# A change to a kernel

A Trainium2 kernel in raw Bass. Each change is traced through the code before it is run; then its result is given, and at the end why.

## The inputs

From the reference program:

~~~python
D_MODEL = 1024
BATCH = 1
SEQ = 256
DEPTH = 1
DEC_BATCH = 8
DEC_SEQ = 8
PAST_LEN = 2048
PAGE_SIZE = 128
MIX_WIDTH = D_MODEL
RET_WIDTH = MIX_WIDTH // 2
RET_HEADS = 4
RET_HEAD_DIM = RET_WIDTH // RET_HEADS
MLSTM_WIDTH = MIX_WIDTH - RET_WIDTH
MLSTM_HEADS = 4
MLSTM_HEAD_DIM = MLSTM_WIDTH // MLSTM_HEADS
CONV_WIDTH = 4
CHUNK = 128
ROPE_BASE = 10000.0
N_EXPERTS = 32
TOP_K = 4
D_FF = D_MODEL
SWIGLU_LIMIT = 7.0
SWIGLU_ALPHA = 1.702
EXPERT_BLOCK = 128
N_MOD = 6
EPS = 1e-6
PROJ_SIZES = (RET_WIDTH, RET_WIDTH, RET_WIDTH, RET_WIDTH, 2 * MLSTM_WIDTH, MLSTM_WIDTH, MLSTM_WIDTH, MLSTM_HEADS, MLSTM_HEADS)
PROJ_COLS = sum(PROJ_SIZES)
kernel_name = 'hybrid_retention_mlstm_moe_step'
_drawn_inputs = setup_inputs
def setup_inputs(seed: int = 0) -> dict:
    key = jax.random.key(seed)
    ks = iter(jax.random.split(key, 32))
    f32 = jnp.float32
    def nrm(shape, scale):
        return jax.random.normal(next(ks), shape, f32) * scale
    return {
        'x_prompt': nrm((BATCH, SEQ, D_MODEL), 1.0),
        'x_sample': nrm((DEC_BATCH, DEC_SEQ, D_MODEL), 1.0),
        'c_prompt': nrm((BATCH, D_MODEL), 1.0),
        'c_sample': nrm((DEC_BATCH, D_MODEL), 1.0),
        'state_ret': nrm((DEPTH, DEC_BATCH, RET_HEADS, RET_HEAD_DIM, RET_HEAD_DIM), 0.5),
        'state_mlstm_c': nrm((DEPTH, DEC_BATCH, MLSTM_HEADS, MLSTM_HEAD_DIM, MLSTM_HEAD_DIM), 0.5),
        'state_mlstm_n': nrm((DEPTH, DEC_BATCH, MLSTM_HEADS, MLSTM_HEAD_DIM), 0.5),
        'state_mlstm_m': nrm((DEPTH, DEC_BATCH, MLSTM_HEADS), 1.0),
        'state_conv': nrm((DEPTH, DEC_BATCH, CONV_WIDTH - 1, 2 * MLSTM_WIDTH), 1.0),
        'w_mod': nrm((DEPTH, D_MODEL, N_MOD * D_MODEL), 0.5 * D_MODEL ** -0.5),
        'b_mod': nrm((DEPTH, N_MOD * D_MODEL), 0.02),
        'g_mix': 1.0 + nrm((DEPTH, D_MODEL), 0.02),
        'g_ffn': 1.0 + nrm((DEPTH, D_MODEL), 0.02),
        'w_in': nrm((DEPTH, D_MODEL, PROJ_COLS), D_MODEL ** -0.5),
        'b_igate': nrm((DEPTH, MLSTM_HEADS), 0.1),
        'b_fgate': jnp.linspace(3.0, 6.0, MLSTM_HEADS, dtype=f32)[None, :] + nrm((DEPTH, MLSTM_HEADS), 0.1),
        'w_conv': nrm((DEPTH, CONV_WIDTH, 2 * MLSTM_WIDTH), CONV_WIDTH ** -0.5),
        'b_conv': nrm((DEPTH, 2 * MLSTM_WIDTH), 0.02),
        'g_ret': 1.0 + nrm((DEPTH, RET_HEADS, RET_HEAD_DIM), 0.02),
        'g_mlstm': 1.0 + nrm((DEPTH, MLSTM_HEADS, MLSTM_HEAD_DIM), 0.02),
        'w_out': nrm((DEPTH, MIX_WIDTH, D_MODEL), MIX_WIDTH ** -0.5),
        'w_router': nrm((DEPTH, D_MODEL, N_EXPERTS), D_MODEL ** -0.5),
        'b_router': nrm((DEPTH, N_EXPERTS), 0.01),
        'w_up': nrm((DEPTH, N_EXPERTS, D_MODEL, 2 * D_FF), D_MODEL ** -0.5),
        'b_up': nrm((DEPTH, N_EXPERTS, 2 * D_FF), 0.02),
        'w_down': nrm((DEPTH, N_EXPERTS, D_FF, D_MODEL), D_FF ** -0.5),
        'b_down': nrm((DEPTH, N_EXPERTS, D_MODEL), 0.02),
        'g_final': 1.0 + nrm((D_MODEL,), 0.02),
    }
def setup_inputs(seed=0):
    import zlib
    import numpy as np
    out = dict(_drawn_inputs(seed))
    spreads = {}
    factors = {'g_ffn': 3.414,
     'g_ret': 7.69,
     'g_mlstm': 8.0,
     'b_router': 5.831,
     'b_up': 8.0,
     'b_down': 33.583,
     'g_final': 9.349}
    for name, (base, spread) in spreads.items():
        noise = np.random.default_rng([zlib.crc32(name.encode()), seed]).standard_normal(out[name].shape)
        drawn = base * np.exp(spread * noise) if base else spread * noise
        out[name] = __import__('jax').numpy.asarray(drawn.astype(out[name].dtype))
    for name, factor in factors.items():
        out[name] = (out[name] * factor).astype(out[name].dtype)
    return out
~~~

## The kernel

This version passes the check below. Parts that the changes do not touch are left out, as marked.

~~~python
import numpy as np
import concourse.bass as bass
from concourse import mybir
from contextlib import ExitStack
D = 1024
KD = D // 128
SEQ, NSEQ, TS = 256, 8, 8
NTOK = SEQ + NSEQ * TS
NT = 3
ROWS = [128, 128, 64]
H = 4
HD = 128
NE = 32
# ... lines 14 to 17 left out
BIG_BLOCK = 128
SIZES = (32, 64, 96, 128)
ROUNDS = -(-NTOK // BIG_BLOCK)
SLOT = 4096
def log_gamma():
    return np.log1p(-np.exp2(-5.0 - np.arange(H, dtype=np.float32))).astype(np.float32)
def constant_tables():
# ... lines 25 to 53 left out
    t["slots"] = np.tile(np.arange(1, ROUNDS * 128 + 1, dtype=f), (128, 1))
# ... lines 55 to 57 left out
def gate_selectors():
    s = np.zeros((128, 4, NTOK), np.float32)
    cond = np.concatenate([np.zeros(SEQ, int), 1 + np.arange(NSEQ * TS) // TS])
    for t in range(4):
        s[32 * t + cond, t, np.arange(NTOK)] = 1
    return s.reshape(128, 4 * NTOK)
def build(nc, a):
    F32, BF, I32, U32 = mybir.dt.float32, mybir.dt.bfloat16, mybir.dt.int32, mybir.dt.uint32
    ALU, ACT, AX = mybir.AluOpType, mybir.ActivationFunctionType, mybir.AxisListType
    X = AX.X
# ... lines 68 to 70 left out
    with ctx:
        WORDS = 53200
        mem = ctx.enter_context(nc.sbuf_tensor("mem", [128, WORDS], F32))
        psum = ctx.enter_context(nc.psum_tensor("psum", [128, 8, 512], F32))
        def at(off, *shape):
            n = int(np.prod(shape))
            assert off + n <= WORDS, (off, shape)
            v = mem[:, off:off + n]
            if len(shape) == 1:
                return v
            names = "abcd"[:len(shape)]
            return v.rearrange(f"p ({' '.join(names)}) -> p {' '.join(names)}",
                               **{k: s for k, s in zip(names, shape)})
        def at_bf(off, *shape):
            n = int(np.prod(shape))
            v = mem[:, off:off + n // 2].bitcast(BF)
# ... lines 87 to 93 left out
        cursor = [6 * SLOT]
        def take(n):
            o = cursor[0]
            cursor[0] += n
            assert cursor[0] <= WORDS, cursor[0]
            return o
        const_off = {}
        C0 = cursor[0]
        for k, v in tabs.items():
            const_off[k] = take(v.shape[1])
        CW = cursor[0] - C0
# ... lines 105 to 109 left out
        cT_off = take(KD * 32)
        cT = at(cT_off, KD, 32)
        P = at_bf(cT_off, NT, 128); bsel = at_bf(cT_off + 192, 128)
        parT = at(take(KD * 32), KD, 32)
        coefA_off = take(KD * 9)
        coefA = at(coefA_off, KD, 9)
        tri_bf = at_bf(coefA_off, 128)
        coefF = at(take(KD * 9), KD, 9)
        stat = at(take(160), 160)
        gt = {k: at(take(NT * H), NT, H) for k in
              ("ipre", "fpre", "fabs", "b", "g", "M", "mt", "mprev", "wint", "expm", "wk", "btot", "mlast")}
        igf = at(take(16), 16)
        m0all = at(take(32), NSEQ, H)
        m0tok = at(take(4), 4)
        cdec = at(take(64), 2, 32)
        nT = at(take(64), 2, 32)
        wg_off = take(KD * 8)
        wg = at(wg_off, KD, 8)
        ones_bf = at_bf(wg_off, 128)
        wr = at(take(KD * NE), KD, NE)
        selS = at(take(4 * 64), 4, 64)
        pos = at(take(NT * 33), NT, 33)
# ... lines 132 to 140 stand in the diff
        idx8 = mem[:, cursor[0]:cursor[0] + 24].bitcast(U32).rearrange("p (t k) -> p t k", t=NT)
        take(24)
        idxf = at(take(24), NT, 8)
        nmax = at(take(4), 4)
        logit = at(take(96), NT, 32)
        pexp = at(take(96), NT, 32)
        ss = at(take(12), 12)
        halves = at(take(4), 4)
        rs = at(take(8), 8)
        B0 = cursor[0]
        o = B0
        hT = at(o, KD, NTOK)
        comb = at(o + 1532, H, HD + 1)
        nrm = at(o + 2048, H, 128)
        xg = at(o, KD, 128)
        Pg = at(o + 1024, NT, 128); G = at(o + 1408, NTOK)
        o += KD * NTOK
        modr = at(o, 12, 128)
        yd = at(o, 2, 512)
        gateA_p = at(o, D); gateA_s = at(o + D, 512)
        o += 1536
        modT = at(o, 48, 9); o += 432
        rk = at(o, NT, 512); rv = at(o + 1536, NT, 512); yfin = at(o, NT, D); prow = at(o + 1536, D)
        acc = yfin; o += 3072
        mo = at(o, NT, 512); rg = at(o + 1536, NT, 512); xin = at(o, NT, D)
        h2p = at_bf(o, 3, NT, D); o += 3072
        rq = at(o, NT, 512); crow = at(o, D); o += 1536
        gateF_p = at(o, D); gateF_s = at(o + D, D)
        gnorm = at(o + 2 * D, 512)
# ... lines 170 to 172 left out
        qkT = at(o, KD, NTOK); o += KD * NTOK
        rT = at(o, KD, NTOK); xnT = rT; o += KD * NTOK
        x2 = at(o5, NT, D)
        lgT = at(o5 + 6144, NTOK)
# ... lines 177 to 179 left out
        actT = at(o5 + 6144, KD, 128); bparts = at_bf(o5 + 7168, 3 * D)
# ... lines 181 to 190 left out
        vmask0 = at(o, NSEQ, HD); convrow = at(o, D); lgTm = at(o, NTOK); o += 1024
# ... lines 192 to 210 left out
        def S(name):
            if name not in sems:
                sems[name] = ctx.enter_context(nc.semaphore(name))
            return sems[name]
        loaded = [S(f"slot{c}_loaded") for c in range(6)]
        used = [S(f"slot{c}_used") for c in range(6)]
        UP, DOWN = 8, 4
        PIECES = UP + DOWN
# ... lines 219 to 222 left out
        def by_size(eng, count, f):
            if count is None:
                f(SIZES[3])
                return
            with eng.If(count <= SIZES[1]):
                with eng.If(count <= SIZES[0]):
                    f(SIZES[0])
                with eng.Else():
                    f(SIZES[1])
                eng.nop()
            with eng.Else():
                with eng.If(count <= SIZES[2]):
                    f(SIZES[2])
                with eng.Else():
                    f(SIZES[3])
                eng.nop()
        def flat(bank0, n):
            return psum[:, bank0:bank0 + -(-n // 512), :].rearrange("p b n -> p (b n)")[:, 0:n]
        def rows_of(t):
            return flat(2 if t < 2 else 6, D)
        def chained(eng, name):
            n = [0]
            def step(ins):
                n[0] += 1
                ins.then_inc(S(name), 1)
                eng.wait_ge(S(name), n[0])
# ... lines 249 to 289 left out
        def _(sp):
            sp.dma_start(crow[0:1, :], a["c_prompt"]).then_inc(S("c_in"), 16)
            sp.dma_start(crow[1:9, :], a["c_sample"]).then_inc(S("c_in"), 16)
            sp.dma_start(ident, a["tables"][:, 0:128]).then_inc(S("tables_in"), 16)
            for n in range(3):
                sp.dma_start(slot8(n), chunk_source(CH[n])).then_inc(loaded[n], 16)
            sp.dma_start(xin[:, 0:2, :], a["x_prompt"][0].rearrange("(t p) d -> p t d", p=128)).then_inc(S("x_in"), 16)
            sp.dma_start(xin[0:64, 2, :], a["x_sample"].rearrange("b t d -> (b t) d")).then_inc(S("x_in"), 16)
            for n in range(3, NCH):
                if n == 6:
                    sp.dma_start(at(C0 + 128, CW - 128), a["tables"][:, 128:CW]).then_inc(S("more_tables_in"), 16)
                    selectors = a["selectors"].rearrange("p (u t) -> p u t", u=4)
                    sp.dma_start(selP, selectors[:, :, 0:128]).then_inc(S("sel_in"), 16)
                    sp.dma_start(selS, selectors[:, :, SEQ:NTOK]).then_inc(S("sel_in"), 16)
                if n >= 4:
                    sp.wait_ge(used[n % 4], n // 4)
                sp.dma_start(slot8(n % 4), chunk_source(CH[n])).then_inc(loaded[n % 4], 16)
            def load_state(i):
                src = a["state_mlstm_c"] if i >= H else a["state_ret"]
                sp.dma_start(S0(i)[:, :, 0:HD], src[0][:, i % H].rearrange("b d e -> d b e"))\
                    .then_inc(S(f"S0_in{i}"), 16)
            for c in (2, 3):
                sp.wait_ge(used[c], USES[c])
            for i in range(2, 2 * H):
                load_state(i)
            sp.wait_ge(S("mod_biased"), 12)
            sp.wait_ge(S("projected"), Q["gateA_s"] + 1)
            load_state(0)
            load_state(1)
            def expert_piece(e, c):
                if c < UP:
                    src = a["w_up"][0][e, 128 * c:128 * c + 128, :]
                    dst = piece_slot(c, 2 * D)
                else:
                    src = a["w_down"][0][e, 256 * (c - UP):256 * (c - UP) + 256, :].rearrange("(p h) n -> p h n", h=2)
                    dst = piece_slot(c, 2, D)
                sp.dma_start(dst, src).then_inc(piece_in[c], 16)
            for i in range(2 * H):
                sp.wait_ge(S("carriedS"), i + 1)
                dst = a["c_s"] if i >= H else a["ret_s"]
                sp.dma_start(dst[0][:, i % H].rearrange("b d e -> d b e"), S0(i)[:, :, 0:HD]).then_inc(S("S0_out"), 16)
            sp.wait_ge(S("S0_out"), 16 * 2 * H)
            for c in (2, 3, 4, 5, 0, 1):
                if c < 4:
                    sp.wait_ge(used[c], USES[c])
                elif c == 5:
                    sp.wait_ge(S("y_ready"), len(GROUPS))
                    sp.wait_ge(S("state_out"), 16 * STORES)
                expert_piece(0, 2 * c)
                expert_piece(0, 2 * c + 1)
            with sp.Fori(1, NE) as e:
                for c in range(PIECES):
# ... lines 342 to 348 stand in the diff
                        for c in range(PIECES):
                            sp.wait_ge(piece_done[c], r * NE + e)
                            expert_piece(e, c)
            with sp.Else():
                sp.nop()
            sp.wait_ge(S("y_out"), 16 * 2)
            sp.wait_ge(S("state_out"), 16 * STORES)
        @block.tensor
        def _(pe):
            def bank_free(q):
                if q >= BANKS:
                    pe.wait_ge(S("evacuated"), q - BANKS + 1)
            def take_chunk(n):
                pe.wait_ge(loaded[n % 4], 16 * (n // 4 + 1))
                return slot8(n % 4)
            pe.wait_ge(S("tables_in"), 16)
# ... lines 365 to 453 left out
            for n in range(4, 20):
# ... lines 455 to 461 left out
                if name.startswith("mqk"):
                    for m in range(4):
                        q = Q[f"{name}_{m}"]
                        bank_free(q)
                        for k in range(KD):
                            last = pe.matmul(psum[:, q % BANKS, 0:NTOK], w[:, k, 128 * m:128 * m + 128], hT[:, k, :],
# ... lines 468 to 495 left out
                if name == "mqk1":
# ... lines 497 to 499 left out
                    for k in range(KD):
                        last = pe.matmul(psum[0:8, q % BANKS, 0:NTOK], wg[:, k, :], hT[:, k, :],
# ... lines 502 to 529 left out
                if name == "rv":
                    for h in range(2 * H):
                        src = (rq, rk)[h // H]
# ... lines 533 to 535 left out
                        for t in range(NT):
                            last = pe.transpose(psum[:, q % BANKS, tok(t)],
                                                src[0:ROWS[t], t, 128 * (h % H):128 * (h % H) + 128],
# ... lines 539 to 544 left out
            def scores(g):
                kind, t = GROUPS[g]
                n = ROWS[t]
                src = qkT if kind else rT
                if g >= 2:
                    pe.wait_ge(S("sT_ready"), g - 1)
                for h in range(H):
                    last = pe.matmul(psum[0:n, score_bank(g), n * h:n * h + n], src[:, H + h, tok(t)],
                                     src[:, h, tok(t)], start=True, stop=True)
                last.then_inc(S("scored"), 1)
            scores(0)
            for g, (kind, t) in enumerate(GROUPS):
                n = ROWS[t]
                w = HD + kind
                src = qkT if kind else rT
# ... lines 560 to 571 left out
                if t < 2:
                    if t == 1:
                        pe.wait_ge(S("carried"), kind + 1)
                        for h in range(H):
                            last = pe.matmul(psum[0:n, 3 + h // 2, 129 * (h % 2):129 * (h % 2) + w],
                                             src[:, h, tok(t)], Cst[:, kind, h, 0:w], start=True, stop=True)
# ... lines 578 to 643 left out
            def turn_normed(t):
# ... lines 645 to 648 left out
                for k in range(KD):
                    last = pe.transpose(flat(0, D)[:, 128 * k:128 * k + n], yfin[0:n, t, 128 * k:128 * k + 128],
# ... lines 651 to 733 left out
            def gather(i, count):
# ... lines 735 to 740 left out
                                                 h2p[:, part, t, 128 * k:128 * k + 128], P[:, t, 0:slots],
                                                 start=(part == 0 and t == 0), stop=(part == 2 and t == NT - 1))
                    last.then_inc(S("gathered"), 1)
                if count is None:
                    products(128)
                    return
                with pe.If(count <= 64):
                    products(64)
                with pe.Else():
                    products(128)
            def up_products(slots, weights):
                if slots in (32, 96):
                    w = weights.rearrange("p (l n) -> p l n", l=2)
                    return [(psum[32 * q:32 * q + 32, g, :], slice(32 * g, 32 * g + 32), w[:, :, 256 * q:256 * q + 256])
                            for g in range(slots // 32) for q in range(4)]
                if slots == 64:
                    return [(psum[64 * q:64 * q + 64, lin, :], slice(0, 64),
# ... lines 758 to 769 stand in the diff
                last.then_inc(S("up_done"), 1)
            def turn_activations(it, slots):
                pe.wait_ge(S("act_ready"), it + 1)
                for j in range(KD * slots // 128):
                    last = pe.transpose(flat(0, D)[:, 128 * j:128 * j + 128],
                                        gt_.rearrange("p u (w i h) -> p u w h i", w=2, h=2)[:, j // 4, j // 2 % 2, j % 2, :],
                                        ident)
                last.then_inc(S("act_turned"), 1)
            def down(it, slots):
                tiles = 1 if slots == 96 else 128 // slots
                pieces = KD // tiles
                for u in range(2):
                    pe.matmul(psum[0:slots, 6 + u, :], bsel[:, 0:slots],
                              bparts[:, 2 * D + 512 * u:2 * D + 512 * u + 512], start=True, stop=False)
                pe.wait_ge(S("actT_ready"), it + 1)
                last = [None] * DOWN
                for j in range(pieces):
                    for u in range(2):
                        for q in range(tiles):
                            piece = q * pieces + j
                            c = piece // 2
                            if slots == 96:
                                turned = actT.rearrange("p j s -> p (j s)")[:, 0:8 * slots] \
                                    .rearrange("p (j s) -> p j s", j=KD)[:, piece, :]
                            else:
                                turned = actT[:, j, slots * q:slots * q + slots]
                            if last[c] is None:
                                pe.wait_ge(piece_in[UP + c], 16 * (it + 1))
                            last[c] = pe.matmul(psum[slots * q:slots * q + slots, 6 + u, :], turned,
                                                piece_slot(UP + c, 2, D)[:, piece % 2, 512 * u:512 * u + 512],
                                                start=(j == 0 and q > 0), stop=(j == pieces - 1))
                for c in range(DOWN):
# ... lines 802 to 808 stand in the diff
                ig = r * (NE + 1) + e
# ... lines 810 to 839 stand in the diff
            with pe.Fori(0, NE) as e:
# ... lines 841 to 855 stand in the diff
                             (prow[5:6, :], a["g_mix"]), (prow[6:7, :], a["g_ffn"]),
                             (prow[7:31, :], a["state_conv"][0].rearrange("b j n -> (b j) n"))):
                act.dma_start(dst, src).then_inc(S("params_in"), 16)
            act.dma_start(nrow[0:32, :], a["state_mlstm_n"][0].rearrange("b h d -> (b h) d")).then_inc(S("nstate_in"), 16)
            act.wait_ge(S("c_in"), 32)
            act.activation(crow[0:9, :], crow[0:9, :], ACT.Silu).then_inc(S("c_silu"), 1)
            def bank(q, n=128):
                return psum[0:n, q % BANKS, :]
            def evac(name, pairs):
                act.wait_ge(S("projected"), Q[name] + 1)
                for dst, src in pairs[:-1]:
                    act.copy(dst, src)
                act.copy(*pairs[-1]).then_inc(S("evacuated"), 1)
            def bq(name):
                return Q[name] % BANKS
            act.wait_ge(S("zeroed"), 1)
            evac("c", [(cT[:, :, 0:9], psum[:, 0, 0:256].rearrange("p (k c) -> p k c", k=KD)[:, :, 0:9])])
            for t in range(4):
                src = a["b_mod"][0].rearrange("(n t j) -> t n j", t=4, j=128)[t]
                act.dma_start(bmod[32 * t:32 * t + 32, :, :], src.partition_broadcast(32)).then_inc(S("bmod_in"), 16)
# ... lines 876 to 885 left out
            def evac_modT(n):
                src = psum[:, bq(f"modT{n}"), 0:128].rearrange("p (t c) -> p t c", t=4)[:, :, 0:9]
                evac(f"modT{n}", [(modT[:, 4 * n:4 * n + 4, :], src)])
# ... lines 889 to 891 left out
            junk = at(o5, D)
# ... lines 893 to 903 left out
            for k in range(KD):
                evac(f"xnT{k}", [(xnT[:, k, :], psum[:, bq(f"xnT{k}"), 0:NTOK])])
# ... lines 906 to 919 left out
            for n in range(4, 20):
# ... lines 921 to 923 left out
                elif name.startswith("mqk"):
                    for m in range(4):
                        k = 4 * int(name[3:]) + m
                        p = psum[:, bq(f"{name}_{m}"), :]
                        evac(f"{name}_{m}", [(xpp[:, k, 3:], p[:, 0:SEQ]),
                                             (xps[:, k, :, 3:], p[:, SEQ:NTOK].rearrange("p (b t) -> p b t", b=NSEQ))])
                else:
                    for t in range(NT):
# ... lines 932 to 938 left out
                        if t < 2:
                            src = psum[:, b, :]
                            if name == "mv":
                                src = src.rearrange("p (h e) -> p h e", h=4)
                            evac(f"{name}_{t}", [(dst(128, 0, 512), src)])
                        else:
                            pairs = []
                            for u in range(2):
                                src = psum[64 * u:64 * u + 64, b, 0:256]
                                if name == "mv":
                                    src = src.rearrange("p (h e) -> p h e", h=2)
                                pairs.append((dst(64, 256 * u, 256 * u + 256), src))
                            evac(f"{name}_{t}", pairs)
                if name == "mqk1":
                    evac("gates", [(lgTm[0:8, :], psum[0:8, bq("gates"), 0:NTOK])])
# ... lines 954 to 968 left out
                if name == "rv":
                    for h in range(2 * H):
                        evac(f"rT{h}", [(rT[:, h, :], psum[:, bq(f"rT{h}"), 0:NTOK])])
                    decays(0)
                if name == "mo":
                    for m in (6, 7, 8, 9):
                        evac_modT(m)
                    for u in range(2):
                        evac(f"gateF_p{u}", [(gateF_p[:, 512 * u:512 * u + 512], bank(Q[f"gateF_p{u}"]))])
# ... lines 978 to 1015 left out
            for k in range(KD):
                act.wait_ge(S("proj2"), k + 1)
                act.copy(hT[:, k, :], psum[:, k % 6, 0:NTOK]).then_inc(S("evac2"), 1)
# ... lines 1019 to 1027 left out
            def take_part(t, part):
                n = ROWS[t]
                if part == 0:
                    act.wait_ge(S("h2_rows"), t + 1)
                    src = rows_of(t)[0:n]
                else:
                    act.wait_ge(S(f"rest{part - 1}"), t + 1)
                    src = yfin[0:n, t, :]
                act.copy(h2p[0:n, part, t, :], src).then_inc(S(f"part{part}"), 1)
# ... lines 1037 to 1056 left out
            def copy_gathered(i, count):
                def copy(slots):
                    act.wait_ge(S("gathered"), i + 1)
                    act.copy(xg[:, :, 0:slots], flat(4, D).rearrange("p (k s) -> p k s", k=KD)[:, :, 0:slots])\
                       .then_inc(S("xg_ready"), 1)
                if count is None:
                    copy(128)
                    return
                with act.If(count <= 64):
# ... lines 1066 to 1068 left out
            def expert(r, e, it, count, count_next):
                ig = r * (NE + 1) + e
                def sigmoid(slots):
                    n = 8 * slots
                    act.wait_ge(S("gate_ready"), it + 1)
                    act.activation(sg.rearrange("p u n -> p (u n)")[:, 0:n], gt_.rearrange("p u n -> p (u n)")[:, 0:n],
                                   ACT.Sigmoid, scale=1.702).then_inc(S("sig_ready"), 1)
                def turned(slots):
                    n = 8 * slots
                    act.wait_ge(S("act_turned"), it + 1)
                    if slots == 96:
                        by_piece = actT.rearrange("p j s -> p (j s)")[:, 0:n] \
                            .rearrange("p (q h g s) -> p h g q s", q=4, h=2, g=3)
                        by_turn = flat(0, n).rearrange("p (g h q s) -> p h g q s", g=3, h=2, q=4)
# ... lines 1083 to 1085 left out
                    act.copy(actT.rearrange("p j s -> p (j s)")[:, 0:n], flat(0, n)).then_inc(S("actT_ready"), 1)
                by_size(act, count, sigmoid)
                copy_gathered(ig + 1, count_next)
                by_size(act, count, turned)
                act.wait_ge(S("Pg_turned"), it + 1)
                act.wait_ge(S("scattered"), 3 * it + 3)
                act.copy(G, psum[:, 2, 0:NTOK]).then_inc(S("G_ready"), 1)
                for c in range(UP, PIECES):
                    act.wait_ge(piece_done[c], it + 1)
                act.copy(yd.rearrange("p u n -> p (u n)"), flat(6, D)).then_inc(S("y_copied"), 1)
            act.wait_ge(S("P_zero"), 1)
            act.wait_ge(S("yd_zero"), 1)
            act.nop().then_inc(S("G_ready"), 1)
            act.nop().then_inc(S("y_copied"), 1)
            copy_gathered(0, None)
            act.wait_ge(S("counts_ready"), 1)
            with act.Fori(0, NE) as e:
# ... lines 1103 to 1109 stand in the diff
                    with act.Fori(0, NE) as e:
                        expert(r, e, r * NE + e, None, None)
            with act.Else():
                act.nop()
            act.dma_start(gfin.rearrange("p u n -> p (u n)"), a["g_final"].partition_broadcast(128)).then_inc(S("gfin_in"), 16)
            for t in range(NT):
                act.wait_ge(S("x3_ready"), t + 1)
                act.wait_ge(S("squares"), 9 + t)
                act.activation(gt_.rearrange("p u n -> p (u n)")[0:ROWS[t], :], x2[0:ROWS[t], t, :], ACT.Square,
                               accum_out=ss[0:ROWS[t], t:t + 1]).then_inc(S("squares"), 1)
            act.wait_ge(S("y_final"), 2)
            act.dma_start(a["y_prompt"][0].rearrange("(t p) d -> p t d", p=128), x2[:, 0:2, :]).then_inc(S("y_out"), 16)
            act.wait_ge(S("y_final"), 3)
            act.dma_start(a["y_sample"].rearrange("b t d -> (b t) d"), x2[0:64, 2, :]).then_inc(S("y_out"), 16)
            act.wait_ge(S("y_out"), 32)
            act.wait_ge(S("state_out"), 16 * STORES)
            act.wait_ge(S("conv_out"), 32)
        @block.gpsimd
        def _(pool):
# ... lines 1129 to 1140 left out
            def rstd(out, src, scale):
                step(pool.tensor_scalar(out, src, scale, EPS, ALU.mult, ALU.add))
                return pool.tensor_tensor(out, out, halves[0:out.shape[0], 0:out.shape[1]], ALU.pow)
            def mod_bias(n):
                pool.wait_ge(S("evacuated"), Q[f"mod{n}"] + 1)
                pool.tensor_tensor(modr[:, n, :], modr[:, n, :], bmod[:, n, :], ALU.add).then_inc(S("mod_biased"), 1)
# ... lines 1147 to 1150 left out
            rstd(rs[:, 0:3], ss[:, 0:3], 1.0 / D).then_inc(S("rstd_ready"), 1)
# ... lines 1152 to 1184 left out
            def mask_queries(i):
                q = (qkT if i >= H else rT)[:, i % H, SEQ:NTOK].rearrange("p (b t) -> p b t", b=NSEQ)
# ... lines 1187 to 1236 left out
            def row_rstd(t):
# ... lines 1238 to 1240 left out
                step(pool.tensor_scalar(r, ss[0:n, 3 + 2 * t:4 + 2 * t], ss[0:n, 4 + 2 * t:5 + 2 * t], 1.0 / D,
                                        ALU.add, ALU.mult))
                step(pool.tensor_scalar(r, r, EPS, None, ALU.add))
                pool.tensor_tensor(r, r, halves[0:n, 0:1], ALU.pow).then_inc(S("rstd_ready"), 1)
                pool.wait_ge(S("rstd_ready"), 2 + t)
            for t in range(NT):
                row_rstd(t)
            pool.wait_ge(S("h2_rows"), NT)
            pool.memset(G, 0.0)
            pool.wait_ge(S("residual"), 6)
            pool.memset(yd, 0.0).then_inc(S("yd_zero"), 1)
            def expert(r, e, it):
                pool.wait_ge(piece_done[UP], it + 1)
                pick_bias(e + 1)
            def pick_bias(e):
                col = bass.ds(e, 1) if not isinstance(e, int) else slice(e, e + 1)
                pool.tensor_copy(bsel, K("biasrow")[:, col].to_broadcast([128, 128])).then_inc(S("bsel_ready"), 1)
            pool.wait_ge(S("bparts_in"), 16 * 12)
            pick_bias(0)
# ... lines 1260 to 1266 stand in the diff
                        expert(r, e, r * NE + e)
            with pool.Else():
                pool.nop()
            for t in range(NT):
                pool.wait_ge(S("squares"), 10 + t)
                n = ROWS[t]
                rstd(rs[0:n, t:t + 1], ss[0:n, t:t + 1], 1.0 / D).then_inc(S("rstd3"), 1)
        @block.vector
        def _(dve):
            step = chained(dve, "dve_step")
            TT, TSC, STT = dve.tensor_tensor, dve.tensor_scalar, dve.scalar_tensor_tensor
            dve.wait_ge(S("rstd_ready"), 1)
            for t in range(NT):
                TSC(xin[0:ROWS[t], t, :], xin[0:ROWS[t], t, :], rs[0:ROWS[t], t:t + 1], None, ALU.mult)\
                    .then_inc(S("xn_ready"), 1)
            def modulate(src, coef, n0, g_row, sem):
                step(STT(coef, modT[:, n0 + 8:n0 + 16, :], 1.0,
                         parT[:, :, g_row:g_row + 1].to_broadcast([128, KD, 9]), ALU.add, ALU.mult))
                for k in range(KD):
                    TSC(hT[:, k, 0:SEQ], src[:, k, 0:SEQ], coef[:, k, 0:1], modT[:, n0 + k, 0:1], ALU.mult, ALU.add)
                def seqs(v):
                    return v[:, :, SEQ:NTOK].rearrange("p k (b t) -> p k b t", b=NSEQ)
                def cols(v):
                    return v.unsqueeze(3).to_broadcast([128, KD, NSEQ, TS])
                step(TT(seqs(hT), seqs(src), cols(coef[:, :, 1:9]), ALU.mult))
                TT(seqs(hT), seqs(hT), cols(modT[:, n0:n0 + 8, 1:9]), ALU.add).then_inc(S(sem), 1)
# ... lines 1293 to 1296 left out
            for j in range(4):
                for k in range(KD):
                    wj = parT[:, k, j:j + 1]
                    outs = (qkT[:, k, 0:SEQ], qkT[:, k, SEQ:NTOK].rearrange("p (b t) -> p b t", b=NSEQ))
                    ins = (xpp[:, k, j:j + SEQ], xps[:, k, :, j:j + TS])
                    for y, x in zip(outs, ins):
                        if j == 0:
                            last = TSC(y, x, wj, parT[:, k, 4:5], ALU.mult, ALU.add)
                        else:
                            last = STT(y, x, wj, y, ALU.mult, ALU.add)
# ... lines 1307 to 1313 left out
            for m, (name, z) in enumerate((("rq", rq), ("rk", rk))):
                for t in range(NT):
# ... lines 1316 to 1325 left out
                    last = TT(v[:, :, 1, :], ta[0:n, :, 1, :], tb[0:n, :, 1, :], ALU.add)
# ... lines 1327 to 1332 left out
            TT(gt["ipre"], gtok[:, :, 0:4], igf[:, 0:4].unsqueeze(1).to_broadcast([128, NT, H]), ALU.add)
            step(TT(gt["fpre"], gtok[:, :, 4:8], igf[:, 4:8].unsqueeze(1).to_broadcast([128, NT, H]), ALU.add))
            STT(gt["fabs"], gt["fpre"], -1.0, gt["fpre"], ALU.mult, ALU.max).then_inc(S("fabs_ready"), 1)
            dve.wait_ge(S("fexp"), 1)
            TSC(gt["fabs"], gt["fabs"], 1.0, None, ALU.add).then_inc(S("fabs_ready"), 1)
# ... lines 1338 to 1348 left out
            for t in range(NT):
# ... lines 1350 to 1352 left out
                if t == 1:
                    TT(gt["mprev"][:, 1, :], gt["mlast"][:, 0, :], gt["btot"][:, 0, :], ALU.add)
# ... lines 1355 to 1360 left out
                step(TT(tbv, psum[0:n, 6, 0:H * n].rearrange("p (h j) -> p h j", h=H),
                        mask[0:n, 0:n].unsqueeze(1).to_broadcast([n, H, n]), ALU.add))
                step(dve.reduce_max(M_[0:n, t, :], tbv, X))
                step(TT(M_[0:n, t, :], M_[0:n, t, :], gt["mprev"][0:n, t, :], ALU.max))
                TT(gt["mt"][0:n, t, :], b_[0:n, t, :], M_[0:n, t, :], ALU.add)
# ... lines 1366 to 1405 left out
            step(dve.reduce_sum(gt["wk"][0:64, 2, :], Wm[0:64, 2, :, TS - 1:64:TS], X))
# ... lines 1407 to 1413 left out
            def carry(g):
# ... lines 1415 to 1417 left out
                def carry_prompt():
# ... lines 1419 to 1424 left out
                    for h in range(H):
                        dec = float(np.exp(lg[h] * np.float32(128))) if kind == 0 else cdec[:, 0, h:h + 1]
                        last = STT(Cst[:, kind, h, 0:w], Cst[:, kind, h, 0:w], dec,
                                   psum[:, 5 + h // 2, 129 * (h % 2):129 * (h % 2) + w], ALU.mult, ALU.add)
                    last.then_inc(S("carried"), 1)
                def carry_samples():
                    for h in range(H):
# ... lines 1432 to 1435 left out
                        if kind == 0:
                            dec = float(np.exp(lg[h] * np.float32(TS)))
                            last = STT(s0, s0, dec, ps, ALU.mult, ALU.add)
                        else:
                            for b in range(NSEQ):
                                STT(s0[:, b, :], s0[:, b, :], cdec[:, 1, H * b + h:H * b + h + 1], ps[:, b, :],
                                    ALU.mult, ALU.add)
# ... lines 1443 to 1445 left out
                            last = TT(nh(1), nh(1), psum[:, 0, NSEQ * h:NSEQ * h + NSEQ], ALU.add)
                        last.then_inc(S("carriedS"), 1)
                carry_prompt() if t < 2 else carry_samples()
            def combine(g):
# ... lines 1450 to 1456 left out
                else:
# ... lines 1458 to 1461 left out
                    TT(cv, cv, pair_view(1, n, w), ALU.add).then_inc(S("combined"), 1)
# ... lines 1463 to 1511 left out
            step(STT(coefF, modT[:, 32:40, :], 1.0, parT[:, :, 6:7].to_broadcast([128, KD, 9]), ALU.add, ALU.mult))
            step(dve.memset(pos, 0.0))
            dve.wait_ge(S("x2_in"), 32)
            def residual(t, u):
# ... lines 1516 to 1526 left out
                TT(xs, xs, gated, ALU.add).then_inc(S("residual"), 1)
# ... lines 1528 to 1531 left out
            def modulate_tile(t):
                dve.wait_ge(S("xn2_turned"), t + 1)
                src = flat(0, D).rearrange("p (k s) -> p k s", k=KD)
                if t < 2:
                    for k in range(KD):
                        last = TSC(hT[:, k, tok(t)], src[:, k, :], coefF[:, k, 0:1], modT[:, 24 + k, 0:1],
                                   ALU.mult, ALU.add)
# ... lines 1539 to 1544 left out
                dst = seqs(hT[:, :, SEQ:NTOK])
                step(TT(dst, seqs(src[:, :, 0:64]), cols(coefF[:, :, 1:9]), ALU.mult))
                TT(dst, dst, cols(modT[:, 24:32, 1:9]), ALU.add).then_inc(S("h2_ready"), 1)
# ... lines 1548 to 1555 left out
            def choose(t):
                n = ROWS[t]
                dve.wait_ge(S("logits"), t + 1)
                TT(logit[0:n, t, :], psum[0:n, 5, 32 * t:32 * t + 32], brout[0:n, :], ALU.add)\
# ... lines 1560 to 1570 left out
                for k in range(4):
                    if k == 0:
                        last = TSC(route[0:n, t, :], K("eidx")[0:n, :], idxf[0:n, t, 0:1], None, ALU.is_equal)
                    else:
                        last = STT(route[0:n, t, :], K("eidx")[0:n, :], idxf[0:n, t, k:k + 1], route[0:n, t, :],
                                   ALU.is_equal, ALU.add)
# ... lines 1577 to 1615 left out
            def expert(r, e, it, count):
                ig = r * (NE + 1) + e
                one_hot(r, e + 1, ig + 1)
# ... lines 1619 to 1626 left out
                    last.then_inc(S("Pg_ready"), 1)
                def swiglu(slots):
                    n = 8 * slots
                    g_, s_, l_ = (v.rearrange("p u n -> p (u n)")[:, 0:n] for v in (gt_, sg, li))
                    gate_in = flat(0, n)
                    lin_in = psum[:, 0, 256:512] if slots == 32 else flat(slots // 64, n)
                    if slots == 96:
                        g_, s_, l_ = (v.rearrange("p (g n) -> p g n", g=3) for v in (g_, s_, l_))
                        gate_in = psum[:, 0:3, 0:256]
                        lin_in = psum[:, 0:3, 256:512]
                    dve.wait_ge(S("up_done"), it + 1)
                    TSC(g_, gate_in, 7.0, None, ALU.min).then_inc(S("gate_ready"), 1)
                    TSC(l_, lin_in, 7.0, -7.0, ALU.min, ALU.max).then_inc(S("lin_clipped"), 1)
                    dve.wait_ge(S("lin_clipped"), it + 1)
                    dve.wait_ge(S("gate_ready"), it + 1)
                    STT(l_, l_, 1.0, g_, ALU.add, ALU.mult).then_inc(S("lin_gated"), 1)
                    dve.wait_ge(S("lin_gated"), it + 1)
# ... lines 1644 to 1658 stand in the diff
                for t in range(NT):
                    n = ROWS[t]
                    gate = gateF_p if t < 2 else gateF_s[0:64]
                    finish_step(TT(acc[0:n, t, :], acc[0:n, t, :], gate, ALU.mult))
                    finish_step(TT(x2[0:n, t, :], x2[0:n, t, :], acc[0:n, t, :], ALU.add))
                for t in range(NT):
# ... lines 1665 to 1671 stand in the diff
                            cols = slice(512 * u, 512 * u + 512)
                            last = TT(acc[0:64, 2, cols], psum[64 * u:64 * u + 64, 3, :], gateF_s[0:64, cols], ALU.mult)
                        finish_step(last)
                    TT(x2[0:n, t, :], x2[0:n, t, :], acc[0:n, t, :], ALU.add).then_inc(S("x3_ready"), 1)
            one_hot(0, 0, 0)
            leave_rest(2, 0)
# ... lines 1678 to 1684 stand in the diff
                n = ROWS[t]
                step(TT(pexp[0:n, t, :], pexp[0:n, t, :], route[0:n, t, :], ALU.mult))
                step(dve.reduce_sum(nmax[0:n, t:t + 1], pexp[0:n, t, :], X))
                step(dve.reciprocal(nmax[0:n, t:t + 1], nmax[0:n, t:t + 1]))
                step(TSC(gate[0:n, t, 0:NE], pexp[0:n, t, :], nmax[0:n, t:t + 1], None, ALU.mult))
            for part in range(3):
                dve.wait_ge(S(f"part{part}"), NT)
            dve.memset(acc, 0.0).then_inc(S("added"), 1)
            dve.wait_ge(S("added"), 1)
# ... lines 1694 to 1700 stand in the diff
                    with dve.Fori(0, NE) as e:
                        expert(r, e, r * NE + e, None)
                finish(NE * ROUNDS)
            with dve.Else():
                finish(NE)
            dve.wait_ge(S("gfin_in"), 16)
            for t in range(NT):
                n = ROWS[t]
                dve.wait_ge(S("rstd3"), t + 1)
                STT(x2[0:n, t, :], x2[0:n, t, :], rs[0:n, t:t + 1], gfin.rearrange("p u n -> p (u n)")[0:n, :],
                    ALU.mult, ALU.mult).then_inc(S("y_final"), 1)
_OUTS = [("y_prompt", (1, SEQ, D)), ("y_sample", (NSEQ, TS, D)),
         ("ret_p", (1, 1, H, HD, HD)), ("c_p", (1, 1, H, HD, HD)), ("n_p", (1, 1, H, HD)), ("m_p", (1, 1, H)),
         ("conv_p", (1, 1, 3, D)),
         ("ret_s", (1, NSEQ, H, HD, HD)), ("c_s", (1, NSEQ, H, HD, HD)), ("n_s", (1, NSEQ, H, HD)),
         ("m_s", (1, NSEQ, H)), ("conv_s", (1, NSEQ, 3, D))]
def kernel(**inputs):
# ... lines 1718 to 1736 left out
~~~

## The check

Each version is built for the chip and then run in the instruction-level simulator with its race detector on. The run must end, and the outputs must be finite and agree with the reference within bounds. A version can fail by a data race, a semaphore race, a deadlock, NaN or inf, wrong values, a read of memory that it has not written, or a refusal by the build. The simulator fills memory that was never written with NaN and refuses most reads of bytes that still belong to an earlier tile.

## Change 1, to the kernel above

~~~diff
--- before.py
+++ after.py
@@ -132,9 +132,9 @@
         gate = at(take(NT * 33), NT, 33)
         route = at_bf(take(NT * NE // 2), NT, NE)
         brout = at(take(NE), NE)
-        counts = at(take(33), 33)
-        counts_i = mem[:, cursor[0]:cursor[0] + 33].bitcast(I32)
-        take(33)
+        counts = at(take(NE + 2), NE + 2)
+        counts_i = mem[:, cursor[0]:cursor[0] + NE + 2].bitcast(I32)
+        take(NE + 2)
         hr = at(take(4), 4)
         mv2 = at(take(8), H, 2)
         top8 = at(take(24), NT, 8)
@@ -342,7 +342,7 @@
                     sp.wait_ge(piece_done[c], e)
                     expert_piece(e, c)
             sp.wait_ge(S("counts_ready"), 1)
-            most = sp.value_load(counts_i[0:1, NE:NE + 1], min_val=0, max_val=NTOK)
+            most = sp.value_load(counts_i[0:1, NE + 1:NE + 2], min_val=0, max_val=NTOK)
             with sp.If(most > BIG_BLOCK):
                 with sp.Fori(1, ROUNDS) as r:
                     with sp.Fori(0, NE) as e:
@@ -758,12 +758,15 @@
                              weights[:, D * lin + 512 * q:D * lin + 512 * q + 512])
                             for lin in range(2) for q in range(2)]
                 return [(psum[:, b, :], slice(0, 128), weights[:, 512 * b:512 * b + 512]) for b in range(4)]
-            def up(it, slots):
-                for c in range(UP):
+            AHEAD = 2
+            def up(it, slots, pieces):
+                for c in pieces:
                     pe.wait_ge(piece_in[c], 16 * (it + 1))
                     for out, cols, moving in up_products(slots, piece_slot(c, 2 * D)):
                         last = pe.matmul(out, xg[:, c, cols], moving, start=(c == 0), stop=False)
                     last.then_inc(piece_done[c], 1)
+                if pieces[-1] < UP - 1:
+                    return
                 pe.wait_ge(S("bsel_ready"), it + 1)
                 for out, cols, moving in up_products(slots, bparts[:, 0:2 * D]):
                     last = pe.matmul(out, bsel[:, cols], moving, start=False, stop=True)
@@ -802,7 +805,7 @@
                     last[c].then_inc(piece_done[UP + c], 1)
             def scatter(it, t):
                 for u in range(2):
-                    out = psum[:, 2 + 2 * t + u, :] if t < 2 else psum[64 * u:64 * u + 64, 3, :]
+                    out = psum[:, 4 + 2 * t + u, :] if t < 2 else psum[64 * u:64 * u + 64, 3, :]
                     last = pe.matmul(out, G[:, tok(t)], yd[:, u, :], start=True, stop=True)
                 last.then_inc(S("scattered"), 1)
             def expert(r, e, it, count, count_next):
@@ -810,30 +813,28 @@
                 pe.wait_ge(S("xg_ready"), ig + 1)
                 pe.wait_ge(S("G_ready"), it + 1)
                 pe.wait_ge(S("added"), 3 * it + 1)
-                by_size(pe, count, lambda slots: up(it, slots))
+                by_size(pe, count, lambda slots: up(it, slots, range(AHEAD)))
+                pe.wait_ge(S("y_copied"), it + 1)
+                scatter(it, 0)
+                scatter(it, 1)
+                by_size(pe, count, lambda slots: up(it, slots, range(AHEAD, UP)))
+                pe.wait_ge(S("added"), 3 * it + 2)
                 gather(ig + 1, count_next)
-                pe.wait_ge(S("y_copied"), it + 1)
-                pe.wait_ge(S("gate_ready"), it + 1)
-                pe.wait_ge(S("lin_clipped"), it + 1)
-                scatter(it, 0)
-                pe.wait_ge(S("xg_ready"), ig + 2)
-                scatter(it, 1)
                 by_size(pe, count, lambda slots: turn_activations(it, slots))
                 pe.wait_ge(S("Pg_ready"), it + 1)
-                pe.wait_ge(S("added"), 3 * it + 2)
                 for t in range(NT):
                     n = ROWS[t]
                     last = pe.transpose(psum[:, 2, tok(t)], Pg[0:n, t, :], ident[0:n, 0:n])
                 last.then_inc(S("Pg_turned"), 1)
                 scatter(it, 2)
+                pe.wait_ge(S("added"), 3 * it + 3)
                 by_size(pe, count, lambda slots: down(it, slots))
-            def last_scatter(its):
+            def last_scatter(its, gathers):
+                pe.wait_ge(S("xg_ready"), gathers)
                 pe.wait_ge(S("G_ready"), its + 1)
                 pe.wait_ge(S("y_copied"), its + 1)
                 pe.wait_ge(S("added"), 3 * its + 1)
                 for t in range(NT):
-                    if t == 2:
-                        pe.wait_ge(S("added"), 3 * its + 2)
                     scatter(its, t)
             gather_first()
             pe.wait_ge(S("counts_ready"), 1)
@@ -841,15 +842,16 @@
                 count = pe.value_load(counts_i[0:1, bass.ds(e, 1)], min_val=0, max_val=NTOK)
                 count_next = pe.value_load(counts_i[0:1, bass.ds(e + 1, 1)], min_val=0, max_val=NTOK)
                 expert(0, e, e, count, count_next)
-            most = pe.value_load(counts_i[0:1, NE:NE + 1], min_val=0, max_val=NTOK)
+            most = pe.value_load(counts_i[0:1, NE + 1:NE + 2], min_val=0, max_val=NTOK)
             with pe.If(most > BIG_BLOCK):
                 with pe.Fori(1, ROUNDS) as r:
+                    pe.wait_ge(S("xg_ready"), r * (NE + 1))
                     gather(r * (NE + 1), None)
                     with pe.Fori(0, NE) as e:
                         expert(r, e, r * NE + e, None, None)
-                last_scatter(NE * ROUNDS)
+                last_scatter(NE * ROUNDS, (NE + 1) * ROUNDS)
             with pe.Else():
-                last_scatter(NE)
+                last_scatter(NE, NE + 1)
         @block.scalar
         def _(act):
             for dst, src in ((prow[0:4, :], a["w_conv"][0]), (prow[4:5, :], a["b_conv"]),
@@ -1103,7 +1105,7 @@
                 count = act.value_load(counts_i[0:1, bass.ds(e, 1)], min_val=0, max_val=NTOK)
                 count_next = act.value_load(counts_i[0:1, bass.ds(e + 1, 1)], min_val=0, max_val=NTOK)
                 expert(0, e, e, count, count_next)
-            most = act.value_load(counts_i[0:1, NE:NE + 1], min_val=0, max_val=NTOK)
+            most = act.value_load(counts_i[0:1, NE + 1:NE + 2], min_val=0, max_val=NTOK)
             with act.If(most > BIG_BLOCK):
                 with act.Fori(1, ROUNDS) as r:
                     copy_gathered(r * (NE + 1), None)
@@ -1260,7 +1262,7 @@
             with pool.Fori(0, NE) as e:
                 expert(0, e, e)
             pool.wait_ge(S("counts_ready"), 1)
-            most = pool.value_load(counts_i[0:1, NE:NE + 1], min_val=0, max_val=NTOK)
+            most = pool.value_load(counts_i[0:1, NE + 1:NE + 2], min_val=0, max_val=NTOK)
             with pool.If(most > BIG_BLOCK):
                 with pool.Fori(1, ROUNDS) as r:
                     with pool.Fori(0, NE) as e:
@@ -1644,15 +1646,16 @@
                     dve.wait_ge(S("sig_ready"), it + 1)
                     TT(g_, l_, s_, ALU.mult).then_inc(S("act_ready"), 1)
                 by_size(dve, count, lambda slots: weighted(128 if slots == 96 else slots))
+                add_scattered(it, 0)
+                add_scattered(it, 1)
                 by_size(dve, count, swiglu)
-                add_scattered(it)
-            def add_scattered(it):
-                for t in range(NT):
-                    dve.wait_ge(S("scattered"), 3 * it + t + 1)
-                    v = acc[:, t, :] if t < 2 else acc[:, 2, 0:512]
-                    src = flat((2, 4, 3)[t], D if t < 2 else 512)
-                    TT(v, v, src, ALU.add).then_inc(S("added"), 1)
+                add_scattered(it, 2)
                 dve.wait_ge(S("added"), 3 * it + 4)
+            def add_scattered(it, t):
+                dve.wait_ge(S("scattered"), 3 * it + t + 1)
+                v = acc[:, t, :] if t < 2 else acc[:, 2, 0:512]
+                src = flat((4, 6, 3)[t], D if t < 2 else 512)
+                TT(v, v, src, ALU.add).then_inc(S("added"), 1)
             def finish(its):
                 finish_step = chained(dve, "finish_step")
                 finish_step(dve.tensor_copy(acc[0:64, 2, 512:D], acc[64:128, 2, 0:512]))
@@ -1665,7 +1668,7 @@
                     n = ROWS[t]
                     dve.wait_ge(S("scattered"), 3 * its + t + 1)
                     if t < 2:
-                        TT(acc[:, t, :], flat(2 + 2 * t, D), gateF_p, ALU.mult).then_inc(S("added"), 1)
+                        TT(acc[:, t, :], flat(4 + 2 * t, D), gateF_p, ALU.mult).then_inc(S("added"), 1)
                         dve.wait_ge(S("added"), 3 * its + 2 + t)
                     else:
                         for u in range(2):
@@ -1678,7 +1681,8 @@
             leave_rest(1, 1)
             leave_rest(2, 1)
             step(dve.tensor_copy(counts[:, 0:NE], psum[:, 0, 0:32]))
-            step(dve.reduce_max(counts[:, NE:NE + 1], counts[:, 0:NE], X))
+            dve.memset(counts[:, NE:NE + 1], 0.0)
+            step(dve.reduce_max(counts[:, NE + 1:NE + 2], counts[:, 0:NE], X))
             dve.tensor_copy(counts_i, counts).then_inc(S("counts_ready"), 1)
             dve.wait_ge(S("softmax_exp"), 1)
             for t in range(NT):
@@ -1694,7 +1698,7 @@
             with dve.Fori(0, NE) as e:
                 count = dve.value_load(counts_i[0:1, bass.ds(e, 1)], min_val=0, max_val=NTOK)
                 expert(0, e, e, count)
-            most = dve.value_load(counts_i[0:1, NE:NE + 1], min_val=0, max_val=NTOK)
+            most = dve.value_load(counts_i[0:1, NE + 1:NE + 2], min_val=0, max_val=NTOK)
             with dve.If(most > BIG_BLOCK):
                 with dve.Fori(1, ROUNDS) as r:
                     one_hot(r, 0, r * (NE + 1))
~~~

### Trace

1. Hunks in order.
- `counts` and `counts_i` grow from 33 to 34 words each.
- SP, PE, ACT, Pool and DVE now load `most` from index 33.
- `up` takes a `pieces` range and returns early when it does not end at piece 7.
- `scatter` t=0 moves from banks 2,3 to 4,5 and t=1 from 4,5 to 6,7; t=2 stays in bank 3.
- PE `expert` is reordered. The waits on `gate_ready`, `lin_clipped` and `xg_ready` ig+2 go; waits on `added` 3it+2 and 3it+3 are placed anew.
- `last_scatter` gains an `xg_ready` wait and loses its mid `added` wait. The round loop gains an `xg_ready` wait.
- DVE splits `add_scattered` around `swiglu`, reads banks (4, 6, 3), and `finish` reads `flat(4 + 2 * t, D)`.
- A memset of `counts[:, 32]` is added.

2. Counts. `tensor_copy(counts_i, counts)` reads all 34 columns. Columns 0..31 come from PSUM, 32 from the new memset, 33 from `reduce_max`, so none is unwritten. The memset has no increment of its own. The `reduce_max` after it is stepped, and its completion is awaited before the copy. The VectorE queue is strict FIFO in the Trainium skill's PSUM page, and its VectorE page says one intervening DVE op removes the stale same-engine read; here there is both an intervening op and a wait. The memset bytes are disjoint from those `reduce_max` touches.

3. Readers of index 32: `count_next` at e=31 loads `bass.ds(32, 1)` = 0, on both PE and ACT, so both pick the 64-slot branch of gather 32. Its `xg` is the dummy expert after the last, which no `up` consumes. At round r, `gather(r * (NE + 1), None)` refills all 128 slots. All five engines load `most` at 33 and thus take the same branch.

4. Space: two words more in all, 8 bytes. The total cannot be formed from the printed lines. Every shifted offset stays word-aligned.

5. `up` split. First call: pieces 0,1, `pieces[-1]` = 1 < 7, returns with `piece_done[0]` and `[1]` incremented. Second call: pieces 2..7, then `bsel_ready`, the bias product and `up_done`. Does the accumulation survive scatters in between? For 128 slots the open groups sit in banks 0..3; for 96 in 0..2; for 64 in 0,1; for 32 in 0. The scatters in between use `start=True` in banks 4..7. By the PSUM page a `first_mm` clears only its own bank, so no open group loses its bits. `start=(c == 0)` occurs once, in the first call.

6. Banks 0..3 at the start of `up(it)`. Bank 0, and at 96 and 128 slots bank 1, was last read by ACT's `turned` copy, and PE's previous `down` waited for `actT_ready`; at 64 slots bank 1 was last read by DVE's `swiglu`, covered by `act_ready`. Bank 2 was last read by the `G` copy, covered by `G_ready` it+1. Bank 3 was last read by add t=2 of it-1. The initial memset gives `added` 1 and each iteration adds 3, so 3it+1 covers it. At it=0 the counts read of bank 0 is covered by PE's `counts_ready`.

7. Banks 4,5 at `scatter(it, 0)`: the last reader is `copy_gathered(ig)`, whose `xg_ready` reaches ig+1, awaited at the top. Next writer is gather ig+1, behind `added` 3it+2, which is add t=0 complete: DVE runs add 0 → 3it+2, add 1 → 3it+3, add 2 → 3it+4. With it=0: 2, 3, 4; it=10: 32, 33, 34; it=31: 95, 96, 97. The counts agree with PE's waits.

8. Banks 6,7 at `scatter(it, 1)`: the last reader is ACT's `yd` copy, `y_copied` it+1 (one nop plus it copies). The next writer is `down`, whose bias matmul stands after `added` 3it+3. That closes for it ≥ 1.

9. At it=0 banks 6,7 held `rows_of(2)`, read by ACT's `take_part(2, 0)` and plausibly DVE's `leave_rest(2, 0)`. The nop that raises `y_copied` would not by itself prove ACT's copy complete. However DVE waits `part0`, `part1` and `part2` at NT before the `acc` memset raises `added` to 1, and PE waits `added` ≥ 1 at it=0. `part1` itself waits on `rest0`, and the memset follows `leave_rest` on DVE. Both readers are ordered before the new early write.

10. Bank 3 at `scatter(it, 2)`, with the removed `gate_ready` and `lin_clipped` waits: is swiglu finished with banks 0..3? `turn_activations` waits `act_ready` it+1, which DVE raises after its own waits on `lin_clipped` and `gate_ready`. This covers bank 2 for the `Pg` transposes, banks 0,1 for the turn, and bank 3. No earlier PE write now lands in 0..3 after `up`.

11. Removed `xg_ready` ig+2: it guarded the old scatter in banks 4,5. The next expert's top wait asks the same count. At a round border, r=1: gathers 0..32 give `xg_ready` 33, and the new wait asks r*33 = 33 before gather 33. The end asks 33, or 99 for three rounds of 33. Both equal the gathers made.

12. SBUF operands. `yd` and `G` are rewritten by ACT after `scattered` 3it+3, when all three scatters have completed. `xg` is rewritten after `gathered` ig+2, and that gather follows both `up` calls on PE, whose matmuls complete in order. `bsel` for e+1 waits on `piece_done[UP]`, after `down`'s bias.

13. Deadlock, it=0. PE runs up 0,1, then the scatters (needing the nops and `yd_zero`), then the rest of `up`. DVE does one_hot and weighted, then add 0 (needs `scattered` 1) and add 1 (needs 2), both issued by PE without needing swiglu. PE's gather needs `added` 2, available. Swiglu then needs `up_done` and `sig_ready`; ACT's sigmoid needs only `gate_ready`. ACT then takes gather 1, `turned`, `Pg_turned`, `scattered` 3 and the `down` pieces, each issued by PE in that order. Add 2 waits for `scattered` 3, which PE issues after `act_ready`, already raised. A middle trip is the same, with `y_copied` from the tail of it-1. The waits inside `one_hot` and `weighted` are left out and not judged.

14. Did moving the adds before `swiglu` disturb `acc`? The three adds touch disjoint rows of `acc`, and the closing wait on 3it+4 orders the next trip. Swiglu works in `gt_`, `sg` and `li`.

15. `last_scatter` and `finish`: after G, y, `added` 3·its+1 and the gathers, t=0,1,2 write banks 4,5 / 6,7 / 3, all free and mutually disjoint, so the dropped mid wait has nothing left to protect. `finish` reads `flat(4)` and `flat(6)` for t<2 and bank 3 for t=2, each after its `scattered` count. Its `added` expectations, 3·its+2+t, match.

16. Weighing: every moved bank has a last reader ordered by a printed wait, the counts match, and no cycle appears in the printed lines. The riskiest new access is the early write of banks 6,7 by `scatter(0, 1)`, closed by `pe.wait_ge(S("added"), 3 * it + 1)` together with DVE's `part` waits. What remains open is the left-out waits in `one_hot` and `weighted`. The forecast is a pass.

Verdict before the run: it passes the check (chance of passing: 88 in 100).

### Result

The version passed the check. It also gave the right result on a Trainium2 chip.

## Why change 1 passed

A near version failed with a data race:

~~~text
PsumBankConflict: PSUM bank conflict (core 0): PE WRITE(psum) and the earlier Activation READ(psum) both use PSUM bank 2, partitions 0-31, and nothing orders them: the earlier instruction is Activation instruction #202 and engine PE is only synchronized with Activation instructions through #201.
Prior Instruction I-3237 : ACT TensorCopy wait:S[scattered]>=R[Activation_tmp_3234] out=[dt.float32@mem_set+30827:[[53200, 128], [1, 320]]] in=[dt.float32@psum_set+1024:[[4096, 128], [1, 320]]]  update:S[G_ready]++1
[cut]
~~~

From that version to this one:

~~~diff
--- before.py
+++ after.py
@@ -812,7 +812,7 @@
                 ig = r * (NE + 1) + e
                 pe.wait_ge(S("xg_ready"), ig + 1)
+                pe.wait_ge(S("G_ready"), it + 1)
                 pe.wait_ge(S("added"), 3 * it + 1)
                 by_size(pe, count, lambda slots: up(it, slots, range(AHEAD)))
-                pe.wait_ge(S("G_ready"), it + 1)
                 pe.wait_ge(S("y_copied"), it + 1)
                 scatter(it, 0)
~~~

The easiest place to break is bank 2 at the head of PE `expert`. Trip it-1 transposes `Pg` into `psum[:, 2, tok(t)]`, and ACT later runs `act.copy(G, psum[:, 2, 0:NTOK])`. The next trip's first `up` writes banks 0..3 for 128 slots and 0..2 for 96, so it must wait for that copy. Here `pe.wait_ge(S("G_ready"), it + 1)` stands above the first `by_size(... up ...)`: one nop plus `it` copies gives it+1, so the copy of it-1 is done.

The near version placed that wait after the first `up`, before `y_copied`. Its message names ACT's read of `psum_set+1024` (bank 2, 320 columns, updating `G_ready`) against a PE write to bank 2. The writer is likely an early `up` matmul with 96 or 128 slots; the message does not print it. The other head waits do not cover the copy: `xg_ready` ends at the gather copy, and `added` is DVE's. The previous `down` waited `actT_ready`, so PE knew ACT likely as far as the turned copy, #201, one short of #202.

The rule is in the PSUM page and the message: two engines on one bank and quadrant need an order. The message decides the simulator case; the page calls it a hardware error.

The trace in hindsight. The forecast was right. Step 6 decided it: "Bank 2 was last read by the `G` copy, covered by `G_ready` it+1", which is the order the near version lacked. Step 16 ranked the early write of banks 6,7 as riskiest; that is a ranking, and step 9's closure of it holds. Recounted: `added` 2, 3, 4 at it=0 and 95, 96, 97 at it=31; `xg_ready` 33 at the border and 99 at the end. Step 9's DVE reader and step 13's view of `one_hot` and `weighted` rested on left-out lines; the pass removes the doubt of a race or hang there on the simulated path. Whether the `most > BIG_BLOCK` rounds were taken is not printed.

To carry over. When matmuls are split and moved earlier in a loop trip, list each PSUM bank they can write at every size and check that the wait for that bank's last reader in the previous trip still stands before the first of them.
